# A change to a kernel

A Trainium2 kernel in raw Bass. Each change is traced through the code before it is run; then its result is given, and at the end why.

## The inputs

From the reference program:

~~~python
D_MODEL = 1024
BATCH = 1
SEQ = 256
DEPTH = 1
DEC_BATCH = 8
DEC_SEQ = 4
PAST_LEN = 2048
PAGE_SIZE = 128
A_HEADS = 8
A_HEAD_DIM = 64
A_WIDTH = A_HEADS * A_HEAD_DIM
DILATED = ((128, 1), (512, 4), (2048, 16))
WIN_MAX = max(w for w, _ in DILATED)
QB = 128
POOL_WINDOWS = (2, 4, 8, 16)
POOL_GROUPS = len(POOL_WINDOWS)
B_WIDTH = D_MODEL - A_WIDTH
POOL_GROUP_DIM = B_WIDTH // POOL_GROUPS
POOL_STATE = max(POOL_WINDOWS) - 1
MIX_IN = 3 * A_WIDTH + B_WIDTH
MIX_OUT = A_WIDTH + B_WIDTH
N_MEM = 256
X_HEADS = 4
X_HEAD_DIM = D_MODEL // X_HEADS
X_WIDTH = X_HEADS * X_HEAD_DIM
N_EXPERTS = 32
TOP_K = 4
D_FF = D_MODEL
SWIGLU_LIMIT = 7.0
SWIGLU_ALPHA = 1.702
MOE_BLOCK = 128
N_BUCKETS = 32
REL_MAX_DIST = WIN_MAX
RMS_EPS = 1e-6
NEG = -1e30
kernel_name = 'hybrid_dilated_pool_moe_decode_step'
_drawn_inputs = setup_inputs
def setup_inputs(seed: int = 0) -> dict:
    key = jax.random.key(seed)
    ks = iter(jax.random.split(key, 32))
    def nrm(shape, scale=1.0):
        return jax.random.normal(next(ks), shape, jnp.float32) * scale
    def gain(shape):
        return 1.0 + nrm(shape, 0.05)
    lb = min(WIN_MAX, PAST_LEN)
    return {
        'x_prompt': nrm((BATCH, SEQ, D_MODEL)),
        'x_sample': nrm((DEC_BATCH, DEC_SEQ, D_MODEL)),
        'cache_k_win': nrm((DEPTH, DEC_BATCH, lb, A_HEADS, A_HEAD_DIM)),
        'cache_v_win': nrm((DEPTH, DEC_BATCH, lb, A_HEADS, A_HEAD_DIM)),
        'state_pool': nrm((DEPTH, DEC_BATCH, POOL_STATE, B_WIDTH)),
        'cache_mem_k': nrm((DEPTH, DEC_BATCH, N_MEM, X_HEADS, X_HEAD_DIM)),
        'cache_mem_v': nrm((DEPTH, DEC_BATCH, N_MEM, X_HEADS, X_HEAD_DIM)),
        'mem_prompt': nrm((BATCH, N_MEM, D_MODEL)),
        'rel_bias': nrm((N_BUCKETS, A_HEADS), 0.5),
        'g_mix': gain((DEPTH, D_MODEL)),
        'w_in': nrm((DEPTH, D_MODEL, MIX_IN), D_MODEL ** -0.5),
        'w_pool': nrm((DEPTH, POOL_GROUPS, POOL_GROUP_DIM, POOL_GROUP_DIM), POOL_GROUP_DIM ** -0.5),
        'pool_scale': gain((DEPTH, B_WIDTH)),
        'w_out': nrm((DEPTH, MIX_OUT, D_MODEL), MIX_OUT ** -0.5),
        'g_mem': gain((DEPTH, D_MODEL)),
        'g_x': gain((DEPTH, D_MODEL)),
        'w_xq': nrm((DEPTH, D_MODEL, X_WIDTH), D_MODEL ** -0.5),
        'w_xk': nrm((DEPTH, D_MODEL, X_WIDTH), D_MODEL ** -0.5),
        'w_xv': nrm((DEPTH, D_MODEL, X_WIDTH), D_MODEL ** -0.5),
        'w_xo': nrm((DEPTH, X_WIDTH, D_MODEL), X_WIDTH ** -0.5),
        'g_ff': gain((DEPTH, D_MODEL)),
        'w_router': nrm((DEPTH, D_MODEL, N_EXPERTS), D_MODEL ** -0.5),
        'b_router': nrm((DEPTH, N_EXPERTS), 0.01),
        'w_gate_up': nrm((DEPTH, N_EXPERTS, D_MODEL, 2 * D_FF), D_MODEL ** -0.5),
        'b_gate_up': nrm((DEPTH, N_EXPERTS, 2 * D_FF), 0.01),
        'w_down': nrm((DEPTH, N_EXPERTS, D_FF, D_MODEL), D_FF ** -0.5),
        'b_down': nrm((DEPTH, N_EXPERTS, D_MODEL), 0.01),
        'g_final': gain((D_MODEL,)),
    }
def setup_inputs(seed=0):
    import zlib
    import numpy as np
    out = dict(_drawn_inputs(seed))
    spreads = {}
    factors = {'g_x': 3.142, 'b_gate_up': 8.0, 'b_down': 8.0}
    for name, (base, spread) in spreads.items():
        noise = np.random.default_rng([zlib.crc32(name.encode()), seed]).standard_normal(out[name].shape)
        drawn = base * np.exp(spread * noise) if base else spread * noise
        out[name] = __import__('jax').numpy.asarray(drawn.astype(out[name].dtype))
    for name, factor in factors.items():
        out[name] = (out[name] * factor).astype(out[name].dtype)
    return out
~~~

## The kernel

This version passes the check below. Parts that the changes do not touch are left out, as marked.

~~~python
import math
from contextlib import ExitStack
import concourse.bass as bass
import numpy as np
from concourse import mybir
P = 128
D = 1024
KC = D // P
SEQ, DEC_B, DEC_T = 256, 8, 4
NS = DEC_B * DEC_T
T = SEQ + NS
TOK = [(0, P), (P, P), (SEQ, NS)]
# ... lines 13 to 76 left out
def build(nc, i, o):
# ... lines 78 to 81 left out
    with ctx:
        def sb(name, shape, dt=f32):
            return ctx.enter_context(nc.sbuf_tensor(name, shape, dt))
        def sem(name):
            return ctx.enter_context(nc.semaphore(name))
# ... lines 87 to 94 left out
        mv = sb("mv", [P, 2, D])
# ... lines 96 to 121 left out
        mvf = mv[:, :, :].rearrange("p t n -> p (t n)")
# ... lines 123 to 130 left out
        before = mkTf[:, 256:384]
# ... lines 132 to 143 left out
        bfr = sb("bfr", [NS, DEC_B, DEC_T, HEADS])
        pp = sb("pp", [P, 4, DEC_T, HEADS])
        pr = sb("pr", [P, 4, DEC_T, HEADS])
        fmask = sb("fmask", [NS, NS])
        cfirst = bs.rearrange("p (g n) -> p g n", n=16)
        pscale = sb("pscale", [P, 4])
        mx = small[:, 256:288]
        gm = small[:, 288:320]
        zs = small[:, 320:352]
        zz = small[:, 352:384]
        stat = small[:, 384:440]
        lateT = att[:, 6912:7424].rearrange("p (c n) -> p c n", n=P)
        qd = att[:, 7424:7680].rearrange("p (c n) -> p c n", c=4)
        own = hn[:, 2, 0:AW + DEC_T]
        kept = wf[:, 15360:15872]
        qrows = wf[0:96, 13824:14336]
        qparts = wf[0:96, 15872:16128].bitcast(bf16)
        rowsel = wf[0:96, 16128:16144].bitcast(bf16)
        ktm = [att[:, 2048 * s:2048 * s + 2048].rearrange("p (k n) -> p k n", n=NMEM) for s in range(2)]
        QB = DEC_B * (NS + DEC_T)
        qm = att[:, 4608:4608 + KC * QB]
        xown = scr[:, 0:D + 16]
        px = att[:, 4096:4352]
        pxT = att[:, 4608:5120].rearrange("p (m b n) -> p m b n", m=2, n=32)
        xkept = [wf[:, 12288 + 1024 * s:13312 + 1024 * s] for s in range(2)]
        logit = att[:, 4096:4192].rearrange("p (t n) -> p t n", n=EXPERTS)
        top = att[:, 4192:4216].rearrange("p (t n) -> p t n", n=8)
        idxf = att[:, 4216:4240].rearrange("p (t n) -> p t n", n=8)
        gate = sb("gate", [P, 3, TOPK])
        hot = att[:, 4240:4624].rearrange("p (t k n) -> p t k n", k=TOPK, n=EXPERTS)
        msk = att[:, 4624:4720].rearrange("p (t n) -> p t n", n=EXPERTS)
        gmat = att[:, 4720:4816].rearrange("p (t n) -> p t n", n=EXPERTS)
        posn = att[:, 4816:4912].rearrange("p (t n) -> p t n", n=EXPERTS)
        prodr = att[:, 4912:5296].rearrange("p (t k n) -> p t k n", k=TOPK, n=EXPERTS)
        gT = att[0:EXPERTS, 5336:5336 + T]
        brow = att[0:1, 5632:5664]
        cntf = att[0:1, 5664:5665]
        table = att[:, 5760:5760 + 3 * NTAB].rearrange("p (t n) -> p t n", n=NTAB)
        expert1 = att[0:96, 6260:6260 + NTAB]
        parts = att[0:96, 6912:7936].bitcast(bf16)
        braw = att[0:96, 8000:10048]
        bdn = scr[0:EXPERTS, 0:D]
        onehot = att[:, 0:192].bitcast(bf16).rearrange("p (t n) -> p t n", n=2 * CAP)
        xe = [att[:, 8000 + 1024 * s:9024 + 1024 * s].rearrange("p (k n) -> p k n", n=2 * CAP) for s in range(2)]
        gc, uc, gu, sg = (att[:, 512 * s:512 * s + 512] for s in (1, 2, 3, 4))
        aT = att[:, 2560:3072].rearrange("p (j h n) -> p j h n", j=4, h=2)
        act_ = uc
        pick = att[0:96, 3776:3808].bitcast(bf16)
        gated = att[:, 3808:4192].rearrange("p (t n) -> p t n", n=2 * CAP)
        back = [att[:, 4240:4240 + T], att[:, 4912:4912 + T]]
        gfin = mvf[:, 0:D]
        taf, tbf = (a[:, :, :].rearrange("p k n -> p (k n)") for a in (ta, tb))
        xout = [wf[:, 4096 + D * t:4096 + D * t + D] for t in range(3)]
        ye = [tbf[:, 0:D], tbf[:, D:2 * D]]
        hparts = [mkTf[:, 512:2048].bitcast(bf16).rearrange("p (s n) -> p s n", n=D),
                  taf[:, 0:1536].bitcast(bf16).rearrange("p (s n) -> p s n", n=D)]
        hparts2 = mvf[0:96, 1024:1536].bitcast(bf16)
        rest = scr[:, D:2 * D]
        MROWS = [P, P, 3 * NS]
        TURN = 7
        bank = [ctx.enter_context(nc.psum_tensor(f"bank{b}", [P, 512], f32)) for b in range(8)]
        sx_bank = bank[7]
        jobs = []
        def add(*name):
            jobs.append(name)
        for t in range(3):
            for h in range(2):
                add("tr1", t, h)
        for c in range(4):
            add("u", c)
        for c in range(3):
            add("qkv", 0, c)
        add("bias_w"), add("bias_f"), add("state")
        for h in range(HEADS):
            add("toep", h)
        add("qkv", 2), add("utp"), add("uts")
        for c in range(3):
            add("qkv", 1, c)
        for t in range(3):
            add("trq", t), add("trk", t)
# ... lines 224 to 230 stand in the diff
        FILL = {(b, lot): [] for b in range(DEC_B) for lot in range(2)}
        for t in range(2):
            for h in range(2):
                FILL[0, t].append(("trm", t, h))
        for n, (t, h) in enumerate([(0, 0), (0, 1), (1, 0), (1, 1)]):
            FILL[1 + n // 2, n % 2].append(("mk", t, h))
            FILL[3, n // 2].append(("trmk", t, h))
            FILL[3 + n, 1].append(("mv", t, h))
        add("qb", 0, 0), add("qb", 0, 1), add("trl", 0)
        for b in range(DEC_B):
            add("qb", b, 2), add("sl", b), add("pt", b)
            if b >= 2:
                add("pvt", b - 2)
            for f in FILL[b, 0]:
                add(*f)
            add("qb", b, 3), add("o", b)
            if b + 1 < DEC_B:
                add("s", b + 1, 0), add("s", b + 1, 1)
            if b + 1 < DEC_B:
                add("qb", b + 1, 0), add("qb", b + 1, 1)
            if b:
                add("pv", b - 1)
            for f in FILL[b, 1]:
                add(*f)
            if b + 1 < DEC_B:
                add("trl", b + 1)
        add("pvt", DEC_B - 2), add("out", 0, 0), add("out", 0, 1), add("pv", DEC_B - 1)
        add("out", 1, 0), add("out", 1, 1), add("pvt", DEC_B - 1), add("out", 2)
        for b in range(2):
            for m in range(2):
                add("trck", b, m, 0), add("trck", b, m, 1)
        for t in range(3):
            add("tr2", t, 0), add("tr2", t, 1)
        for c in range(8):
            add("xq", c)
        XUNITS = [(hp, qt) for hp in range(2) for qt in range(2)]
        CROSS = [("keys", 2), ("scores", 1), ("xs", 0), ("keys", 3), ("scores", 2), ("xs", 1), ("xpt", 0), ("keys", 4), ("scores", 3),
                 ("xo_", 0), ("keys", 5), ("scores", 4), ("xs", 2), ("xpt", 1), ("keys", 6), ("scores", 5), ("xo_", 1), ("keys", 7),
                 ("scores", 6), ("xs", 3), ("scores", 7), ("xpt", 2), ("xo_", 2)]
        for kind, n in CROSS:
            if kind == "keys":
                for m in range(2):
                    add("trck", n, m, 0), add("trck", n, m, 1)
            elif kind != "scores":
                add(kind, n)
        add("xpts"), add("xpt", 3), add("xo_", 3)
        for g in range(2):
            for h in range(2):
                add("pvx", g, h)
        for g in range(2):
            add("pvxt", g)
        add("xo", 0, 0), add("xo", 0, 1), add("xo", 2), add("xo", 1, 0)
        add("tr3", 0, 0), add("tr3", 0, 1), add("xo", 1, 1), add("route", 0)
        add("tr3", 2, 0), add("tr3", 2, 1), add("route", 2)
        add("pos", 0), add("pos", 2)
        add("tr3", 1, 0), add("tr3", 1, 1), add("route", 1)
        add("pos", 1), add("count")
        number = {name: n for n, name in enumerate(jobs)}
        assert len(number) == len(jobs)
        bank_full = [sem(f"bank_full{b}") for b in range(TURN)]
        bank_free = [sem(f"bank_free{b}") for b in range(TURN)]
        def place(name):
            n = number[name]
            return n % TURN, n // TURN
        def take(pe, *name):
            b, use = place(name)
            if use:
                pe.wait_ge(bank_free[b], use)
            return bank[b], bank_full[b]
        def product(eng, *name):
            b, use = place(name)
            eng.wait_ge(bank_full[b], use + 1)
            return bank[b], bank_free[b]
        def read_out(eng, *name):
            b, use = place(name)
            eng.wait_ge(bank_free[b], use + 1)
        loaded = {}
        def load(eng, name, out, in_):
            eng.dma_start(out, in_).then_inc(loaded[name], 16)
        for n in ("x0", "x1", "x2", "rel", "cbias", "cfresh", "cfirst", "ident", "before", "iota", "gcol", "wr",
                  "state", "wpool", "pscale", "toep", "mem", "expert", "diag", "xdiag", "braw0", "braw1", "braw2", "brow", "bdn",
                  "gfin"):
            loaded[n] = sem(f"loaded_{n}")
        gff_in = sem("gff_in")
        wide_in = [sem(f"wide_in{k}") for k in range(KC)]
        slim_in = [sem(f"slim_in{k}") for k in range(KC)]
        wide_used = sem("wide_used")
        slim_used = sem("slim_used")
        out_used = sem("out_used")
        k_in = [sem("k_in0"), sem("k_in1")]
        v_in = sem("v_in")
        late_k, late_v = sem("late_k"), sem("late_v")
        ck_in = [sem(f"ck_in{s}") for s in range(4)]
        cv_in = [sem(f"cv_in{s}") for s in range(8)]
        toep_out = sem("toep_out")
        consts = sem("consts")
        squares = sem("squares")
        normed = sem("normed")
        rb_rep = sem("rb_rep")
        pooled = sem("pooled")
        summed = sem("summed")
        expd = sem("expd")
        scaled = sem("scaled")
        scored = sem("scored")
        gmax = sem("gmax")
        shifted = sem("shifted")
        sexp = sem("sexp")
        zpart = sem("zpart")
        zall = sem("zall")
        prob = sem("prob")
        xs_part = sem("xs_part")
        xs_full = sem("xs_full")
        qm_in = sem("qm_in")
        xmax_in = sem("xmax_in")
        xexp = sem("xexp")
        xprob = sem("xprob")
        parts_in = sem("parts_in")
        qrows_in = sem("qrows_in")
        qparts_in = sem("qparts_in")
        qd_in = sem("qd_in")
        toph = sem("toph")
        hots = sem("hots")
# ... lines 353 to 359 stand in the diff
        onehot_in, pick_in, xe_in, xg_full, gc_in, uc_in, gu_in, sg_in, a_in, at_full, at_in, y_read = (
            sem(n) for n in ("onehot_in", "pick_in", "xe_in", "xg_full", "gc_in", "uc_in", "gu_in", "sg_in", "a_in", "at_full",
                             "at_in", "y_read"))
        gated_in, back_full, back_in, z_full, z_read = (sem(n) for n in ("gated_in", "back_full", "back_in", "z_full", "z_read"))
        xsum = sem("xsum")
        tall = sem("tall")
        hparts_in = sem("hparts_in")
        gt_full, gt_in = sem("gt_full"), sem("gt_in")
        fin = sem("fin")
        bank_g, bank_u, bank_t, bank_b, bank_y = bank[0:5]
        bank_z, bank_x = bank[5:7], bank[7]
        ROUTED = (0, 2, 1)
        BACK = [(0, 0), (2, None), (0, 1), (1, 0), (1, 1)]
        LAST = (2, 0, 1)
        KEEP = PAST - DEC_T
# ... lines 375 to 382 stand in the diff
            return i[name][0].rearrange("(k p) n -> k p n", p=P)
        SLIM = ["w_xk", "w_xv", "w_out", "w_xq", "w_xo"]
        LEAVES = [0, 4, 1, 5, 2, 6, 3, 7]
        SLIM_LAST = [("mk", 1, 1), ("mv", 1, 1), ("out", 2), ("xq", 7), None]
        block = ctx.enter_context(nc.Block())
        @block.sync
        def _(sp):
            for t, (t0, n) in enumerate(TOK):
                src = i["x_prompt"][0, t0:t0 + n, :] if t < 2 else i["x_sample"].rearrange("b t d -> (b t) d")
                load(sp, f"x{t}", x[0:n, t, :], src)
            load(sp, "ident", ident[:, :], i["c_ident"])
            load(sp, "gcol", gcol[:, :, :], i["g_all"])
            load(sp, "rel", rb[0:BUCKETS, :], i["rel_bias"])
            for k in range(KC):
                sp.dma_start(wide[:, k, :], w_in[k]).then_inc(wide_in[k], 16)
            load(sp, "cbias", cb[:, 0:TOEP + 6 * P + 4 * NS], i["c_bias"])
            load(sp, "cfresh", fmask[:, :], i["c_fresh"])
            load(sp, "state", state, i["state_pool"][0].rearrange("b s d -> (b s) d"))
            load(sp, "cfirst", bs, i["c_first"])
# ... lines 402 to 411 stand in the diff
                    sp.wait_ge(bank_full[b], use + 1)
                src = wch(SLIM[r])
                for n, k in enumerate(LEAVES if r == 3 else range(KC)):
                    if r == 3:
                        sp.wait_ge(out_used, n // 2 + 1)
                    sp.dma_start(slim[:, k, :], src[k]).then_inc(slim_in[k], 16)
            slim_round(0)
# ... lines 419 to 429 stand in the diff
                sp.dma_start(dst[:, 4:8, :], src.rearrange("(p t) h d -> p t (h d)", p=P)[:, 0:4, :]).then_inc(s, 16)
            b, use = place(("qkv", 1, 2))
            sp.wait_ge(bank_full[b], use + 1)
            window(kwin[0], i["cache_k_win"], 0, k_in[0])
            window(vwin, i["cache_v_win"], 0, v_in)
# ... lines 435 to 459 stand in the diff
            for b in range(4):
                cache_mem(cmem[4 + b], "cache_mem_v", b, cv_in[b])
            for s in range(3):
                load(sp, f"braw{s}", braw[32 * s:32 * s + 32, :], i["b_gate_up"][0])
            for b in range(4, DEC_B):
# ... lines 465 to 485 stand in the diff
            load(sp, "brow", brow, i["b_router"])
            load(sp, "expert", expert1, i["c_expert"])
            sp.wait_ge(stored["mv"], 16)
            load(sp, "gfin", gfin, i["g_final_rows"])
            def gate_up(e, c):
                rows = i["w_gate_up"][0, e].rearrange("e d n -> (e d) n") if not isinstance(e, int) else i["w_gate_up"][0, e]
                return rows.rearrange("(p k) n -> p k n", k=KC)[:, 2 * c:2 * c + 2, :]
            def down(e, h):
                rows = i["w_down"][0, e].rearrange("e d n -> (e d) n") if not isinstance(e, int) else i["w_down"][0, e]
                return rows[512 * h:512 * h + 512, :].rearrange("(p j) n -> p j n", j=4)
            def step0():
# ... lines 497 to 503 stand in the diff
            def step(e, n):
                for c in range(4):
                    sp.wait_ge(wide_used, 8 * n + 2 * c + 2)
                    sp.dma_start(wide[:, 2 * c:2 * c + 2, :], gate_up(ds(e, 1), c)).then_inc(wide_in[2 * c], 16)
                for h in range(2):
# ... lines 509 to 515 stand in the diff
            crowd = sp.value_load(most[0:1, 0:1], min_val=0, max_val=T)
            with sp.If(crowd > CAP):
                with sp.Fori(1, ROUNDS) as j:
                    with sp.Fori(0, EXPERTS) as e:
                        step(e, j * EXPERTS + e)
            for c, t in enumerate(LAST):
                n = TOK[t][1]
                sp.wait_ge(fin, c + 1)
# ... lines 524 to 530 stand in the diff
            def link(ins):
                step[0] += 1
                ins.then_inc(pool_done, 1)
                pool.wait_ge(pool_done, step[0])
            nc.gpsimd.memset(ones[:, :], 1.0).then_inc(consts, 1)
            pool.dma_start(o["pool_sample"][0, :, 0:STATE - DEC_T, :], i["state_pool"][0, :, DEC_T:STATE, :]).then_inc(stored["pool"], 16)
# ... lines 537 to 546 stand in the diff
            pool.dma_start(o["pool_sample"][0, :, STATE - DEC_T:STATE, :], hn[0:NS, 2, 512:1024]).then_inc(stored["pool"], 16)
            for c, (kp, ks) in ((1, ("k_win_prompt", "k_win_sample")), (2, ("v_win_prompt", "v_win_sample"))):
                read_out(pool, "qkv", 0, c), read_out(pool, "qkv", 1, c), read_out(pool, "qkv", 2)
# ... lines 550 to 560 stand in the diff
                            for h in range(2):
                                read_out(pool, "mk", t, h)
                        pool.dma_start(o["mem_k_prompt"][0, 0].rearrange("(t p) h d -> p t (h d)", p=P),
                                       hn[:, 0:2, :]).then_inc(stored["mk"], 16)
            for t in range(2):
# ... lines 566 to 571 stand in the diff
            for s in (1, 2):
                link(nc.gpsimd.tensor_tensor(braw[32 * s:32 * s + 32, :], braw[32 * s:32 * s + 32, :],
                                             parts[32 * s:32 * s + 32, :], ALU.subtract))
            for s in (1, 2):
# ... lines 576 to 581 stand in the diff
            pool.wait_ge(normed, 9)
            link(nc.gpsimd.tensor_copy(hparts[0][:, 0, :], hn[:, 0, :]))
            link(nc.gpsimd.tensor_tensor(rest, hn[:, 0, :], hparts[0][:, 0, :], ALU.subtract))
            link(nc.gpsimd.tensor_copy(hparts[0][:, 1, :], rest))
            link(nc.gpsimd.tensor_tensor(rest, rest, hparts[0][:, 1, :], ALU.subtract))
            link(nc.gpsimd.tensor_copy(hparts[0][:, 2, :], rest))
            pool.wait_ge(tall, 1)
            pool.wait_ge(stored["mv"], 16)
            link(nc.gpsimd.tensor_copy(hparts2, hn[0:96, 2, :]))
            for s in (1, 2):
                r = slice(NS * s, NS * s + NS)
                link(nc.gpsimd.tensor_tensor(hn[r, 2, :], hn[r, 2, :], hparts2[r, :], ALU.subtract))
                link(nc.gpsimd.tensor_copy(hparts2[r, :], hn[r, 2, :]))
            link(nc.gpsimd.tensor_tensor(hn[64:96, 2, :], hn[64:96, 2, :], hparts2[64:96, :], ALU.subtract))
            nc.gpsimd.tensor_copy(hparts2[64:96, :], hn[64:96, 2, :]).then_inc(hparts_in, 1)
            pool.wait_ge(hparts_in, 1)
            pool.wait_ge(normed, 11)
            b_, use = place(("xo", 1, 1))
            pool.wait_ge(bank_full[b_], use + 1)
            for h in range(2):
                c = slice(512 * h, 512 * h + 512)
                link(nc.gpsimd.tensor_copy(hparts[1][:, 0, c], hn[:, 1, c]))
                link(nc.gpsimd.tensor_tensor(rest[:, c], hn[:, 1, c], hparts[1][:, 0, c], ALU.subtract))
                link(nc.gpsimd.tensor_copy(hparts[1][:, 1, c], rest[:, c]))
# ... lines 606 to 611 stand in the diff
            pool.wait_ge(stored["mv"], 16)
        @block.scalar
        def _(act):
            A = nc.scalar.activation
            step = [0]
            def link(ins):
                step[0] += 1
                ins.then_inc(act_done, 1)
                act.wait_ge(act_done, step[0])
            def root(col, n, src, junk, wait_eps=False):
                link(A(junk, src, ACT.Square, accum_out=meansq[0:n, col:col + 1]))
                A(stat[0:n, col:col + 1], meansq[0:n, col:col + 1], ACT.Sqrt, bias=eps[0:n, :], scale=1.0 / D).then_inc(squares, 1)
            act.wait_ge(consts, 2)
            for t, (t0, n) in enumerate(TOK):
                act.wait_ge(loaded[f"x{t}"], 16)
                root(t, n, x[0:n, t, :], hn[0:n, t, :])
            def rows_out(t):
                for c in range(3):
                    ps, s = product(act, "qkv", t, c)
                    A(qkvn[:, c, t, :], ps[:, :], ACT.Copy, scale=HD ** -0.5 if c == 0 else 1.0).then_inc(s, 1)
            for c in range(4):
                ps, s = product(act, "u", c)
                A(uP[:, c, STATE:UP], ps[:, 0:SEQ], ACT.Copy)
                link(A(unew[:, c, :], ps[:, SEQ:T], ACT.Copy))
                A(uS[:, c, :, STATE:US], ps[:, SEQ:T].rearrange("p (b t) -> p b t", t=DEC_T), ACT.Copy).then_inc(s, 1)
            rows_out(0)
            ps, s = product(act, "state")
            A(uS[:, :, :, 0:STATE], ps[:, 0:480].rearrange("p (g b n) -> p g b n", g=4, n=STATE), ACT.Copy).then_inc(s, 1)
            for h in range(HEADS):
                ps, s = product(act, "toep", h)
                A(toep_sb[h // 5][:, h % 5, :], ps[:, 0:TOEP], ACT.Copy).then_inc(s, 1)
            ps, s = product(act, "qkv", 2)
            for c in range(3):
                ins = A(qkvn[0:NS, c, 2, :], ps[NS * c:NS * c + NS, :], ACT.Copy, scale=HD ** -0.5 if c == 0 else 1.0)
            ins.then_inc(s, 1)
            ps, s = product(act, "utp")
            A(hn[0:STATE, 2, 0:512], ps[0:STATE, :], ACT.Copy).then_inc(s, 1)
            ps, s = product(act, "uts")
            A(hn[0:NS, 2, 512:1024], ps[0:NS, :], ACT.Copy).then_inc(s, 1)
            read_out(act, "qkv", 2)
            b_, use = place(("qkv", 1, 2))
            act.wait_ge(bank_full[b_], use + 1)
            for c in range(3):
                ins = A(qrows[NS * c:NS * c + NS, :], qn[0:NS, 2, :], ACT.Copy)
            ins.then_inc(qrows_in, 1)
            rows_out(1)
            for t, (t0, n) in enumerate(TOK):
                for name, dst in (("trq", qT), ("trk", kT)):
                    ps, s = product(act, name, t)
                    A(dst[:, :, t0:t0 + n], ps[:, :].rearrange("p (c n) -> p c n", n=P)[:, :, 0:n], ACT.Copy).then_inc(s, 1)
            act.wait_ge(loaded["pscale"], 16)
            act.wait_ge(toep_out, 32)
            for g in range(4):
                ps, s = product(act, "pool", g)
                A(tb[:, 4 + g, :], ps[:, 0:T], ACT.Copy, scale=pscale[:, g:g + 1]).then_inc(s, 1)
            def unit_exp(u):
                nk = P * (UNITS[u][1] + 1)
                act.wait_ge(summed, 2 * u + 2)
                for h in range(2):
                    A(lg[u % 2][:, h, 0:nk], lg[u % 2][:, h, 0:nk], ACT.Exp, bias=stat[:, 8 + 4 * (u % 2) + h:9 + 4 * (u % 2) + h],
                      accum_out=stat[:, 10 + 4 * (u % 2) + h:11 + 4 * (u % 2) + h]).then_inc(expd, 1)
            def unit_pt(u):
                w = 2 * P * (UNITS[u][1] + 1)
                ps, s = product(act, "pt", u)
                A(pT[u % 2].rearrange("p c n -> p (c n)")[:, 0:w], ps[:, 0:w], ACT.Copy).then_inc(s, 1)
            def unit_out(u):
                hp, qt = UNITS[u]
                ps, s = product(act, "o", u)
                A(tb[:, hp, P * qt:P * qt + P], ps[:, 0:P], ACT.Copy).then_inc(s, 1)
            act.wait_ge(loaded["mem"], 16)
            for t in range(2):
                root(3 + t, P, hn[:, t, :], mkTf[:, 0:D] if t == 0 else mkTf[:, D:2 * D])
            def fill(name):
                kind, t, h = name
                ps, s = product(act, *name)
                if kind == "trm":
                    for c in range(4):
                        ins = A(ta[:, 4 * h + c, P * t:P * t + P], ps[:, P * c:P * c + P], ACT.Copy,
                                scale=gcol[:, 1, 4 * h + c:4 * h + c + 1])
                    ins.then_inc(s, 1)
                elif kind == "mk":
# ... lines 693 to 695 left out
                else:
                    A(mv[:, t, 512 * h:512 * h + 512], ps[:, :], ACT.Copy).then_inc(s, 1)
# ... lines 698 to 743 left out
            act.wait_ge(stored["mk"], 16)
            act.wait_ge(stored["pool"], 48)
# ... lines 746 to 755 left out
            act.wait_ge(stored["kv"], 64)
# ... lines 757 to 760 left out
            def prompt_exp(u):
                act.wait_ge(summed, 17 + u)
                ps, _ = product(act, "xs", u)
                A(lg[u % 2][:, 0, :], ps[:, 0:256], ACT.Exp, bias=stat[:, 8 + 4 * (u % 2):9 + 4 * (u % 2)],
                  accum_out=stat[:, 10 + 4 * (u % 2):11 + 4 * (u % 2)]).then_inc(expd, 1)
                b_, _ = place(("xs", u))
# ... lines 767 to 842 left out
        def _(dve):
# ... lines 844 to 858 left out
            def norm(col, n, src, dst, count):
                inverse_root(col, n, count)
                V.tensor_scalar(dst, src, stat[0:n, col:col + 1], None, ALU.mult).then_inc(normed, 1)
            def norm_turned(t, n, count):
                norm(16 + t, n, x[0:n, t, :].rearrange("n (p k) -> n k p", k=KC), hn[0:n, t, :].rearrange("n (k p) -> n k p", p=P), count)
            def gained(name, dst, col, tiles=(0, 1, 2)):
                for t in tiles:
                    t0, n = TOK[t]
                    for h in range(2):
                        ps, s = product(dve, name, t, h)
                        V.tensor_tensor(dst[:, 4 * h:4 * h + 4, t0:t0 + n], ps[:, :].rearrange("p (c n) -> p c n", n=P)[:, :, 0:n],
# ... lines 870 to 918 left out
            for h in range(2):
                ps, s = product(dve, "fresh", h)
                dst = bfr[:, :, :, :].rearrange("p b t (c h) -> p h c (b t)", h=2)[:, h]
                V.tensor_tensor(dst, dst, ps[0:NS, 0:128].rearrange("p (c q) -> p c q", q=NS), ALU.add).then_inc(s, 1)
# ... lines 923 to 1009 left out
            def residual(name, t, halves=(0, 1)):
                if t < 2:
                    n = P
                    for h in halves:
                        ps, s = product(dve, name, t, h)
                        dst = x[0:n, t, 512 * h:512 * h + 512]
                        V.tensor_tensor(dst, dst, ps[0:n, :], ALU.add).then_inc(s, 1)
                    return
                ps, s = product(dve, name, 2)
                for part in range(2):
                    for h in range(2):
                        dst = x[0:NS, 2, 512 * h:512 * h + 512]
                        g = NS * (2 * part + h)
                        ins = V.tensor_tensor(dst, dst, ps[g:g + NS, :], ALU.add)
# ... lines 1024 to 1031 left out
            dve.wait_ge(stored["kv"], 64)
# ... lines 1033 to 1042 left out
            def xmax(u):
# ... lines 1044 to 1046 left out
                ps, _ = product(dve, "xs", u)
# ... lines 1048 to 1148 left out
            def add_back(pair, q, last=False):
# ... lines 1150 to 1153 left out
                if t < 2:
                    dst = x[:, t, 512 * h:512 * h + 512]
                    ins = V.tensor_tensor(dst, dst, bk[:, :], ALU.add)
                else:
                    for h in range(2):
                        dst = x[0:NS, 2, 512 * h:512 * h + 512]
                        ins = V.tensor_tensor(dst, dst, bk[NS * h:NS * h + NS, :], ALU.add)
# ... lines 1161 to 1210 left out
        def _(pe):
# ... lines 1212 to 1228 left out
            for k in range(KC):
                pe.wait_ge(wide_in[k], 16)
# ... lines 1231 to 1282 left out
            for t, (t0, n) in enumerate(TOK):
                for ci, name, src in ((0, "trq", qn), (1, "trk", kn)):
                    read_out(pe, *(("qkv", t, ci) if t < 2 else ("qkv", 2)))
                    ps, s = take(pe, name, t)
                    for c in range(4):
                        ins = TR(ps[:, P * c:P * c + n], src[0:n, t, P * c:P * c + P], ident[0:n, 0:n])
# ... lines 1289 to 1354 left out
            def fill(name):
# ... lines 1356 to 1362 left out
                elif kind in ("mk", "mv"):
# ... lines 1364 to 1366 left out
                    for k in range(KC):
                        if t == 0 and h == 0:
                            pe.wait_ge(slim_in[k], 16 if kind == "mk" else 32)
                        ins = M(ps[:, :], ta[:, k, P * t:P * t + P], slim[:, k, 512 * h:512 * h + 512], start=k == 0, stop=k == KC - 1)
                    ins.then_inc(s, 1)
                else:
                    read_out(pe, "mk", t, h)
# ... lines 1374 to 1490 left out
            def xvalues(u):
# ... lines 1492 to 1494 left out
                for h in range(2):
                    for c in range(2):
                        z = P * (2 * h + c)
                        hd = XHD * (2 * hp + h) + P * c
                        for m in range(2):
                            ins = M(ps[:, z:z + P], mv[:, m, hd:hd + P], pT[u % 2][:, 2 * h + m, :], start=m == 0, stop=m == 1)
# ... lines 1501 to 1576 left out
            tile1.append(take(pe, "xo", 1, 1))
# ... lines 1578 to 1631 left out
            def step_(n, i, pair, first=False):
# ... lines 1633 to 1640 left out
                for k in range(KC):
                    if k % 2 == 0:
                        pe.wait_ge(wide_in[k], 16 * n + 32)
# ... lines 1644 to 1705 left out
def kernel(**inputs):
# ... lines 1707 to 1721 left out
    return tuple(r.results[0][f"out_{n}"] for n, _ in _OUTS)
~~~

## The check

Each version is built for the chip and then run in the instruction-level simulator with its race detector on. The run must end, and the outputs must be finite and agree with the reference within bounds. A version can fail by a data race, a semaphore race, a deadlock, NaN or inf, wrong values, a read of memory that it has not written, or a refusal by the build. The simulator fills memory that was never written with NaN and refuses most reads of bytes that still belong to an earlier tile. The race detector takes semaphore waits and drains, with what follows from them, as order. Queue order serves between TensorE's matmuls and transposes, except in the row-tile case below; on another engine it does not order a compute instruction's write after an earlier compute instruction's read, whatever the distance. It also counts as data races, when nothing orders them, two engines on one PSUM bank and 32-partition quadrant, reads included; two matmuls from different row tiles of one tiling mode into one bank and quadrant; and two Pool instructions in which different Q7 cores both read or both write the same 16 partitions, the cores being counted from each operand's start partition. A wait on an engine's compute instruction covers its earlier compute instructions. Most reads of SBUF or PSUM bytes last written under another tensor's name are refused, padding included.

## Change 1, to the kernel above

~~~diff
--- before.py
+++ after.py
@@ -224,7 +224,6 @@
         add("fresh", 0), add("fresh", 1)
         for g in range(4):
             add("pool", g)
-        COPIES = [6, 4, 2, 1, 0, 1, 1, 1, 2, 2, 5, 2, 2, 3]
         ROUND_AT = {3: 1, 7: 2}
         UNITS = [(hp, qt) for hp in range(4) for qt in range(2)]
         add("s", 0, 0), add("s", 0, 1)
@@ -353,7 +352,8 @@
         gexp = sem("gexp")
         gmats = sem("gmats")
         most_in = sem("most_in")
-        stored = {n: sem(f"stored_{n}") for n in ("copies", "kv", "pool", "mk", "mv", "y")}
+        stored = {n: sem(f"stored_{n}") for n in ("kv", "pool", "mk", "mv", "y")}
+        moved_in = [sem("moved_in0"), sem("moved_in1")]
         dve_done = sem("dve_done")
         act_done = sem("act_done")
         pool_done = sem("pool_done")
@@ -375,8 +375,8 @@
         pieces = []
         for b in range(DEC_B):
             for src, dst in (("cache_k_win", "k_win_sample"), ("cache_v_win", "v_win_sample")):
-                for h in range(2):
-                    pieces.append(tuple(ap.rearrange("s h d -> (s h d)").rearrange("(c a n) -> c a n", c=2, a=32)[h]
+                for h in range(4):
+                    pieces.append(tuple(ap.rearrange("s h d -> (s h d)").rearrange("(c a n) -> c a n", c=4, a=16)[h]
                                         for ap in (o[dst][0, b, 0:KEEP], i[src][0, b, DEC_T:PAST])))
         w_in = i["w_in"][0].rearrange("(k p) n -> k p n", p=P)
         def wch(name):
@@ -402,10 +402,6 @@
             load(sp, "wpool", wpool, i["w_pool"][0].rearrange("g c e -> c g e"))
             load(sp, "pscale", pscale[:, :], i["pool_scale_col"])
             load(sp, "iota", iota[:, :], i["c_iota"])
-            def copy(n):
-                for _ in range(n):
-                    dst, src = pieces.pop(0)
-                    sp.dma_start(dst, src).then_inc(stored["copies"], 16)
             def slim_round(r):
                 if r and r != 3:
                     b, use = place(SLIM_LAST[r - 1])
@@ -419,11 +415,9 @@
             b, use = place(("tr1", 2, 1))
             sp.wait_ge(bank_full[b], use + 1)
             load(sp, "mem", hn[:, 0:2, :], i["mem_prompt"][0].rearrange("(t p) d -> p t d", p=P))
-            copy(COPIES.pop(0))
             sp.wait_ge(toep_out, 32)
             skew = bass.AP(toep_dram.tensor, P - 1, [[HEADS * TOEP - 1, P], [TOEP, HEADS], [1, SEQ]])
             load(sp, "toep", bias, skew)
-            copy(COPIES.pop(0))
             def window(dst, cache, b, s):
                 src = cache[0, b]
                 sp.dma_start(dst[:, 0:4, :], src[PAST - 512:PAST].rearrange("(p t) h d -> p t (h d)", p=P)).then_inc(s, 16)
@@ -435,25 +429,20 @@
             window(kwin[1], i["cache_k_win"], 1, k_in[1])
             sp.wait_ge(stored["pool"], 48)
             load(sp, "diag", own, i["c_diag"])
-            copy(COPIES.pop(0))
             for b in range(1, DEC_B):
                 if b + 1 < DEC_B:
                     sp.wait_ge(scored, b)
                     window(kwin[(b + 1) % 2], i["cache_k_win"], b + 1, k_in[(b + 1) % 2])
                 if b in ROUND_AT:
                     slim_round(ROUND_AT[b])
-                else:
-                    copy(COPIES.pop(0))
                 bb, use = place(("pv", b - 1))
                 sp.wait_ge(bank_full[bb], use + 1)
                 window(vwin, i["cache_v_win"], b, v_in)
-            copy(COPIES.pop(0))
             sp.wait_ge(scored, DEC_B)
             def cache_mem(dst, name, b, s):
                 sp.dma_start(dst, i[name][0, b].rearrange("(m p) h d -> p m (h d)", p=P)).then_inc(s, 16)
             for b in range(4):
                 cache_mem(cmem[b], "cache_mem_k", b, ck_in[b])
-            copy(COPIES.pop(0))
             slim_round(3)
             bb, use = place(("pvt", DEC_B - 1))
             sp.wait_ge(bank_full[bb], use + 1)
@@ -465,21 +454,17 @@
                 bb, use = place(("trck", b - 4, 1, 1))
                 sp.wait_ge(bank_full[bb], use + 1)
                 cache_mem(cmem[b - 4], "cache_mem_k", b, ck_in[b - 4])
-                if b == 5:
-                    copy(COPIES.pop(0))
             for b in range(4, DEC_B):
                 bb, use = place(("trck", b, 1, 1))
                 sp.wait_ge(bank_full[bb], use + 1)
                 cache_mem(cmem[b - 4], "cache_mem_v", b, cv_in[b])
             slim_round(4)
-            copy(COPIES.pop(0))
             read_out(sp, "xpt", 3)
             b, use = place(("xo_", 3))
             sp.wait_ge(bank_full[b], use + 1)
             load(sp, "xdiag", xown, i["c_xdiag"])
             load(sp, "before", before, i["c_before"])
             load(sp, "wr", wr, i["w_router"][0].rearrange("(p k) n -> p k n", k=KC))
-            copy(COPIES.pop(0))
             b, use = place(("pvxt", 1))
             sp.wait_ge(bank_full[b], use + 1)
             load(sp, "bdn", bdn, i["b_down"][0])
@@ -497,7 +482,6 @@
                 sp.wait_ge(wide_used, 8)
                 for c in range(4):
                     sp.dma_start(wide[:, 2 * c:2 * c + 2, :], gate_up(0, c)).then_inc(wide_in[2 * c], 16)
-                copy(COPIES.pop(0))
                 for h in range(2):
                     sp.wait_ge(slim_used, 4 * h + 4)
                     sp.dma_start(slim[:, 4 * h:4 * h + 4, :], down(0, h)).then_inc(slim_in[4 * h], 16)
@@ -509,7 +493,6 @@
                     sp.wait_ge(slim_used, 8 * n + 4 * h + 4)
                     sp.dma_start(slim[:, 4 * h:4 * h + 4, :], down(ds(e, 1), h)).then_inc(slim_in[4 * h], 16)
             step0()
-            copy(len(pieces))
             with sp.Fori(1, EXPERTS) as e:
                 step(e, e)
             sp.wait_ge(most_in, 1)
@@ -524,7 +507,8 @@
                 dst = o["y_prompt"][0, TOK[t][0]:TOK[t][0] + n, :] if t < 2 else o["y_sample"].rearrange("b t d -> (b t) d")
                 sp.dma_start(dst, xout[t][0:n, :]).then_inc(stored["y"], 16)
             sp.wait_ge(stored["y"], 48)
-            sp.wait_ge(stored["copies"], 16 * 4 * DEC_B)
+            sp.wait_ge(moved_in[0], 16 * 4 * DEC_B)
+            sp.wait_ge(moved_in[1], 16 * 4 * DEC_B)
         @block.gpsimd
         def _(pool):
             step = [0]
@@ -537,10 +521,22 @@
             gff_rows = i["g_all"][:, 3, :].rearrange("(b k) a -> a b k", k=KC)
             for a in range(KC):
                 pool.dma_start(gff[16 * a:16 * a + 16, :], gff_rows[a], allow_slow_non_contiguous=True).then_inc(gff_in, 16)
+            moved = [0]
+            def copies(n):
+                for _ in range(n):
+                    lane = moved_in[moved[0] % 2]
+                    if moved[0] > 1:
+                        pool.wait_ge(lane, 16 * (moved[0] // 2))
+                    dst, src = pieces.pop(0)
+                    pool.dma_start(dst, src).then_inc(lane, 16)
+                    moved[0] += 1
+            pool.wait_ge(wide_in[1], 16)
+            copies(10)
             for h in range(HEADS):
                 read_out(pool, "toep", h)
             pool.dma_start(toep_dram[:, 0:5, :], toep_sb[0]).then_inc(toep_out, 16)
             pool.dma_start(toep_dram[:, 5:8, :], toep_sb[1]).then_inc(toep_out, 16)
+            copies(3)
             read_out(pool, "utp")
             pool.dma_start(o["pool_prompt"][0, 0], hn[0:STATE, 2, 0:512]).then_inc(stored["pool"], 16)
             read_out(pool, "uts")
@@ -550,11 +546,14 @@
                 pool.dma_start(o[kp][0, 0].rearrange("(t p) h d -> p t (h d)", p=P), qkvn[:, c, 0:2, :]).then_inc(stored["kv"], 16)
                 pool.dma_start(o[ks][0, :, KEEP:PAST].rearrange("b t h d -> b t (h d)"),
                                qkvn[0:NS, c, 2, :]).then_inc(stored["kv"], 16)
+            copies(2)
             for b in range(DEC_B):
                 pool.wait_ge(scored, b + 1)
                 nc.gpsimd.partition_all_reduce(gm, mx, P, bass.bass_isa.ReduceOp.max).then_inc(gmax, 1)
+                copies(1)
                 pool.wait_ge(zpart, b + 1)
                 nc.gpsimd.partition_all_reduce(zz, zs, P, bass.bass_isa.ReduceOp.add).then_inc(zall, 1)
+                copies(1)
                 if b in (3, 4):
                     if b == 3:
                         for t in range(2):
@@ -566,6 +565,7 @@
                 for h in range(2):
                     read_out(pool, "mv", t, h)
             pool.dma_start(o["mem_v_prompt"][0, 0].rearrange("(t p) h d -> p t (h d)", p=P), mv[:, :, :]).then_inc(stored["mv"], 16)
+            copies(12)
             for s in range(3):
                 pool.wait_ge(loaded[f"braw{s}"], 16)
             link(nc.gpsimd.tensor_copy(parts, braw))
@@ -576,6 +576,7 @@
                 link(nc.gpsimd.tensor_copy(parts[32 * s:32 * s + 32, :], braw[32 * s:32 * s + 32, :]))
             link(nc.gpsimd.tensor_tensor(braw[64:96, :], braw[64:96, :], parts[64:96, :], ALU.subtract))
             nc.gpsimd.tensor_copy(parts[64:96, :], braw[64:96, :]).then_inc(parts_in, 1)
+            copies(8)
             pool.wait_ge(parts_in, 1)
             b_, use = place(("pvxt", 1))
             pool.wait_ge(bank_full[b_], use + 1)
@@ -606,6 +607,7 @@
                 link(nc.gpsimd.tensor_tensor(rest[:, c], rest[:, c], hparts[1][:, 1, c], ALU.subtract))
                 nc.gpsimd.tensor_copy(hparts[1][:, 2, c], rest[:, c]).then_inc(hparts_in, 1)
                 pool.wait_ge(hparts_in, 2 + h)
+            copies(len(pieces))
             pool.wait_ge(stored["kv"], 64)
             pool.wait_ge(stored["pool"], 48)
             pool.wait_ge(stored["mk"], 16)
~~~

### Trace

1. Hunks in order.
   - `COPIES` list removed.
   - `stored` loses "copies"; `moved_in` adds two semaphores.
   - `pieces`: split `c=2, a=32` becomes `c=4, a=16`, four per cache and batch row.
   - Sync: the `copy` helper, its scheduled calls and `copy(len(pieces))` removed.
   - Sync's end: the wait on `stored["copies"]` becomes one wait on each `moved_in` lane.
   - Pool: `copies(n)` with a per-lane wait, a wait on `wide_in[1]`, and calls of 10, 3, 2, 1+1 per batch row, 12, 8 and the remainder.

   No SBUF tile, PSUM bank or on-chip address changes.

2. Shapes. `o[dst][0, b, 0:KEEP]` has KEEP = PAST - DEC_T = 2048 - 4 = 2044 rows of 8 × 64 = 512 elements, so 1,046,528 elements. Do the new factors divide it? 4 × 16 = 64, and 1,046,528 / 64 = 16,352 exactly. The old split was 2 × 32 = 64 as well, so the row is still 16,352 fp32 = 65,408 bytes. Index `[h]` with h in 0..3 selects dim c and leaves `[16, 16352]` on both sides. Four pieces cover c = 0..3, hence the whole cache row. The inner `tuple(...)` is evaluated inside the loop, so h is not captured late.

3. Piece count. 8 batch rows × 2 caches × 4 = 64. Pool consumption: 10, then 3 (13), then 2 (15), then 2 × 8 in the loop (31), then 12 (43), then 8 (51). `copies(len(pieces))` evaluates its argument once, at the call, as 64 - 51 = 13, and the loop pops 13, ending at 64. No pop runs on an empty list. Every piece is issued once.

4. Leftover users of the removed names. The old list had 14 entries; the removed scheduled calls are one after "mem", one after "toep", one after "diag", five in the loop (b = 1, 2, 4, 5, 6, as 3 and 7 are in `ROUND_AT`), one after the loop, one before `slim_round(3)`, one at `b == 5`, one after `slim_round(4)`, one after "wr", one in `step0`: 14. The `else:` around the loop's call goes with it, so no empty branch remains. The final wait on `stored["copies"]` is replaced. Uses in omitted lines cannot be seen; the printed `stored` waits elsewhere name kv, pool, mk, mv and y only.

5. Lane semaphores, by hand. Could a wait be met by a mixture of increments?
   - moved = 0: lane 0, no wait, +16.
   - moved = 1: lane 1, no wait, +16.
   - moved = 2: lane 0, waits 16 × 1 = 16, which only DMA 0 can supply.
   - moved = 3: lane 1, waits 16, only from DMA 1.
   - moved = 30: lane 0, waits 240; DMAs 0, 2, ..., 28 are 15 of them, 240.
   - moved = 63: lane 1, waits 16 × 31 = 496; DMAs 1, 3, ..., 61 are 31 of them, 496.

   At each wait the value demanded is the full total issued on that lane, so a lane never has two DMAs in flight. The Trainium skill's DMA page warns that two in-flight DMAs on one semaphore can fill each other's count; this line closes that: `pool.wait_ge(lane, 16 * (moved[0] // 2))`.

6. Final waits. Each lane gets 32 DMAs × 16 = 512. Sync waits `16 * 4 * DEC_B` = 512 on each, exactly full. Stopping earlier than the last landed byte is excluded, since 512 is reached only when all 32 have completed.

7. The wait on `wide_in[1]`. Which increments can bring it to 16? Sync's `sp.dma_start(wide[:, k, :], w_in[k]).then_inc(wide_in[k], 16)` gives 16 for k = 1. Later rounds use `wide_in[2 * c]`, even indices only, in both `step0` and `step`. So a single DMA meets it. Could it block? Sync issues these loads with no printed wait before them, so nothing of Pool's is needed first.

8. Deadlock through Pool. Each new wait on a lane depends only on an earlier DRAM-to-DRAM copy, which itself waits for nothing once issued. Sync's waits on `toep_out` (32), `stored["pool"]` (48) and `loaded` consumers are delayed, not cut off. In the batch loop, `copies(1)` sits after the all-reduce that raises `gmax`, and before the wait on `zpart`; the chain that yields `zpart` needs `gmax`, which was issued earlier, so no cycle forms. The second `copies(1)` follows the instruction raising `zall`. The last group comes after `hparts_in` reaches 3, before waits on kv, pool, mk and mv. Sync's end waits for it, while nothing printed in Pool up to that group waits on sync's end. The chain is free of loops.

9. DRAM races. Is any destination byte written twice? Copies write `k_win_sample` and `v_win_sample` rows 0..2043 of each b; the fresh rows go to `[0, :, KEEP:PAST]`, rows 2044..2047. Disjoint. Sources are inputs, `DEC_T:PAST`, that nothing printed writes. Two lanes in flight hold different pieces, thus different bytes. Neither order on a queue nor between lanes is relied upon.

10. Neighbours on Pool. `copies(8)` lands between the `tensor_copy` raising `parts_in` and `pool.wait_ge(parts_in, 1)`; the copies touch no `parts` byte, and the wait still precedes the later work. Likewise in the loop `gm` and `zz` are untouched by DRAM traffic. `link` counts with `pool_done`, which copies do not raise, so its step numbers remain right. After `copies(10)`, the toep stores still follow `read_out(pool, "toep", h)` for all heads, so their data is guarded as before.

11. Legality. Pool may issue plain DMAs (SWDGE); no cast, accumulate or transpose occurs. The last dim is contiguous, and the leading size 16 on both sides gives all 16 engines. Is there a descriptor overflow? The hang page names too many descriptors in the Pool queue's SBUF carveout; here 16 long rows per copy and at most two copies in flight make that small. Semaphores: bank 14, loaded 26, the rest as printed come to about 141, under the 256 on the core, of which some are reserved; net growth is one.

12. Removal on sync. Do the taken-out copies carry any order others used? Their only increment was `stored["copies"]`, whose only printed wait is sync's last. The waits around them (`toep_out`, `scored`, `bank_full`) all stay. Sync simply arrives sooner at loads that are each behind their own waits.

13. Weighing. Counts (64 pieces, 512 per lane), shapes, disjointness and wait chains all close. The riskiest new access is the pair of copy lanes reusing a semaphore, closed by `pool.wait_ge(lane, 16 * (moved[0] // 2))`; next is the missing-piece question, closed by `copies(len(pieces))`. The remaining doubt lies in omitted lines and in build limits for Pool-issued DMAs with 65,408-byte rows. The forecast is a pass.

Verdict before the run: it passes the check (chance of passing: 93 in 100).

### Result

The version passed the check. It also gave the right result on a Trainium2 chip.

## Why change 1 passed

A near version failed with a semaphore race:

~~~text
SemaphoreRace: Pool (I-380) waits for semaphore $208 stored_copies >= 16, which can be met by Pool (I-377) (incremented it to 16) and also by Pool (I-378) (incremented it to 32): on hardware the wait may pass after either.
~~~

From that version to this one:

~~~diff
--- before.py
+++ after.py
@@ -353,5 +353,6 @@
         gmats = sem("gmats")
         most_in = sem("most_in")
-        stored = {n: sem(f"stored_{n}") for n in ("copies", "kv", "pool", "mk", "mv", "y")}
+        stored = {n: sem(f"stored_{n}") for n in ("kv", "pool", "mk", "mv", "y")}
+        moved_in = [sem("moved_in0"), sem("moved_in1")]
         dve_done = sem("dve_done")
         act_done = sem("act_done")
@@ -507,5 +508,6 @@
                 sp.dma_start(dst, xout[t][0:n, :]).then_inc(stored["y"], 16)
             sp.wait_ge(stored["y"], 48)
-            sp.wait_ge(stored["copies"], 16 * 8 * DEC_B)
+            sp.wait_ge(moved_in[0], 16 * 4 * DEC_B)
+            sp.wait_ge(moved_in[1], 16 * 4 * DEC_B)
         @block.gpsimd
         def _(pool):
@@ -523,8 +525,9 @@
             def copies(n):
                 for _ in range(n):
+                    lane = moved_in[moved[0] % 2]
                     if moved[0] > 1:
-                        pool.wait_ge(stored["copies"], 16 * (moved[0] - 1))
+                        pool.wait_ge(lane, 16 * (moved[0] // 2))
                     dst, src = pieces.pop(0)
-                    pool.dma_start(dst, src).then_inc(stored["copies"], 16)
+                    pool.dma_start(dst, src).then_inc(lane, 16)
                     moved[0] += 1
             pool.wait_ge(wide_in[1], 16)
~~~

The place most easily broken is the reuse of a completion semaphore by copies that Pool keeps two deep in flight. In the near version one semaphore, `stored["copies"]`, served all of them: with `moved[0]` at 2 the wait was `16 * (moved[0] - 1)` = 16, while two DMAs of 16 each were already issued. The message says exactly that: `stored_copies >= 16` can be met by I-377 and also by I-378.

Here `lane = moved_in[moved[0] % 2]` gives each in-flight slot its own semaphore, and `pool.wait_ge(lane, 16 * (moved[0] // 2))` asks for everything issued so far on that lane: 16 before the second DMA on lane 0, 496 before the last on lane 1. No later DMA on the lane exists when the wait runs, so only its predecessors can meet it. Sync's ends ask 16 × 4 × 8 = 512 per lane, all 32 copies.

The deciding rule is in the Trainium skill's DMA page: one semaphore per in-flight slot, since a later DMA's engine completions can fill an earlier one's count. The message reports that hazard: the second DMA's increment is ordered neither after the wait nor after the first DMA's increment, which the wait counts.

The trace in hindsight. The forecast was right. Step 5 decided it: its counts recount correctly (lane 0 at 30: 240; lane 1 at 63: 496), and step 6's 512 agrees. Piece count 64, the 16,352-element row, the total of 14 removed calls and the row split at 2044 also recount.

Step 4's list of removed calls adds up: 1 + 1 + 1 + 5 + 1 + 5 = 14, the length of the old `COPIES`.

Steps 4 and 11 rested partly on left-out lines: other users of removed names, and the semaphore total of about 141. The pass settles both, and the build's acceptance of the 65,408-byte rows; the chip run gave right results.

To carry over. When DMAs are kept several deep in flight, check that each increment which a wait on a completion semaphore does not count is ordered after that wait or after the increments it counts. One semaphore per in-flight slot, with each wait asking for the full total issued on it so far, is one way to ensure this.
